# A change to a kernel

A Trainium2 kernel in Tile. Each change is traced through the code before it is run; then its result is given, and at the end why.

## The inputs

From the reference program:

~~~python
D_MODEL = 2048
BATCH = 1
SEQ = 512
DEPTH = 1
HEAD_DIM = 128
N_MIX_HEADS = D_MODEL // HEAD_DIM
A_HEADS = N_MIX_HEADS // 4
B_HEADS = (N_MIX_HEADS - A_HEADS) // 2
C_HEADS = N_MIX_HEADS - A_HEADS - B_HEADS
A_DK = HEAD_DIM
A_DV = HEAD_DIM
A_W = A_HEADS * A_DK
B_W = B_HEADS * HEAD_DIM
C_W = C_HEADS * HEAD_DIM
MIX_W = A_W + B_W + C_W
IN_SPLITS = [A_W, A_W, A_W, A_W, B_W, B_W, B_W, B_HEADS, C_W, C_W, C_W]
IN_COLS = sum(IN_SPLITS)
A_CHUNK = 64
B_Q_BLOCK = 128
C_BLOCK = 256
C_TOPK = 3
C_Q_BLOCK = 64
D_FF = 5632
CONV_W = 3
PLE_DIM = 256
EPS = 1e-6
TINY = 1e-30
NEG = -1e30
kernel_name = "hymba_style_hgrn2_fox_moba_hybrid"
_drawn_inputs = setup_inputs
def setup_inputs(seed: int = 0) -> dict:
    key = jax.random.key(seed)
    ks = jax.random.split(key, 21)
    f32 = jnp.float32
    def nrm(k, shape, scale):
        return jax.random.normal(k, shape, f32) * scale
    return {
        "x": nrm(ks[0], (BATCH, SEQ, D_MODEL), 1.0),
        "p": nrm(ks[1], (DEPTH, BATCH, SEQ, PLE_DIM), 1.0),
        "attn_norm": 1.0 + nrm(ks[2], (DEPTH, D_MODEL), 0.02),
        "w_in": nrm(ks[3], (DEPTH, D_MODEL, IN_COLS), D_MODEL ** -0.5),
        "fox_bf": nrm(ks[4], (DEPTH, B_HEADS), 0.1),
        "lb_logits": nrm(ks[5], (DEPTH, A_W), 0.1),
        "hgrn_onorm": 1.0 + nrm(ks[6], (DEPTH, A_DV), 0.02),
        "fox_qnorm": 1.0 + nrm(ks[7], (DEPTH, HEAD_DIM), 0.02),
        "fox_knorm": 1.0 + nrm(ks[8], (DEPTH, HEAD_DIM), 0.02),
        "moba_qnorm": 1.0 + nrm(ks[9], (DEPTH, HEAD_DIM), 0.02),
        "moba_knorm": 1.0 + nrm(ks[10], (DEPTH, HEAD_DIM), 0.02),
        "w_out": nrm(ks[11], (DEPTH, MIX_W, D_MODEL), MIX_W ** -0.5),
        "ffn_norm": 1.0 + nrm(ks[12], (DEPTH, D_MODEL), 0.02),
        "w_gate": nrm(ks[13], (DEPTH, D_MODEL, D_FF), D_MODEL ** -0.5),
        "w_up": nrm(ks[14], (DEPTH, D_MODEL, D_FF), D_MODEL ** -0.5),
        "conv_w": nrm(ks[15], (DEPTH, CONV_W, D_FF), CONV_W ** -0.5),
        "conv_b": nrm(ks[16], (DEPTH, D_FF), 0.01),
        "w_down": nrm(ks[17], (DEPTH, D_FF, D_MODEL), D_FF ** -0.5),
        "ple_norm": 1.0 + nrm(ks[18], (DEPTH, D_MODEL), 0.02),
        "w_ple_gate": nrm(ks[19], (DEPTH, D_MODEL, D_MODEL), D_MODEL ** -0.5),
        "w_ple_proj": nrm(ks[20], (DEPTH, PLE_DIM, D_MODEL), PLE_DIM ** -0.5),
    }
def setup_inputs(seed=0):
    import zlib
    import numpy as np
    out = dict(_drawn_inputs(seed))
    spreads = {}
    factors = {'attn_norm': 4.015,
     'fox_bf': 4.382,
     'hgrn_onorm': 8.0,
     'fox_qnorm': 8.0,
     'fox_knorm': 8.0,
     'moba_qnorm': 8.0,
     'moba_knorm': 8.0,
     'ffn_norm': 11.855,
     'conv_b': 32.2,
     'ple_norm': 200.0,
     'p': 8.0,
     'w_ple_gate': 8.0,
     'w_ple_proj': 8.0}
    for name, (base, spread) in spreads.items():
        noise = np.random.default_rng([zlib.crc32(name.encode()), seed]).standard_normal(out[name].shape)
        drawn = base * np.exp(spread * noise) if base else spread * noise
        out[name] = __import__('jax').numpy.asarray(drawn.astype(out[name].dtype))
    for name, factor in factors.items():
        out[name] = (out[name] * factor).astype(out[name].dtype)
    return out
~~~

## The kernel

This version passes the check below. Parts that the changes do not touch are left out, as marked.

~~~python
import math
from contextlib import ExitStack
import concourse.bass as bass
import concourse.tile as tile
from concourse import mybir
from concourse._compat import with_exitstack
from concourse.masks import make_identity
F32 = mybir.dt.float32
F32R = mybir.dt.float32r
I32 = mybir.dt.int32
AF = mybir.ActivationFunctionType
ALU = mybir.AluOpType
AX = mybir.AxisListType
P = 128
T = 512
NT = T // P
D = 2048
KT = D // P
NB = 512
A_H, B_H, C_H = 4, 6, 6
D_FF = 5632
NJ = D_FF // NB
PLE = 256
EPS = 1e-6
TINY = 1e-30
NEG = -1e30
QSCALE = 128 ** -0.5
AQ, AFC, AI, AG = 0, 512, 1024, 1536
BQ, BK, BV, BF_ = 2048, 2816, 3584, 4352
CQ, CK, CV = 4358, 5126, 5894
CHUNK = 1056
class Group:
    def __init__(self, form, w, rows, cols, act, kts, evac, need=None, kpg=4, kpc=2, kgs=None, banks="gggg"):
        self.form, self.w, self.rows, self.cols, self.act = form, w, rows, cols, act
        self.n = sum(n for _, n in cols)
        self.evac = evac
        self.need = need
        self.kgs = kgs or [kts[i : i + kpg] for i in range(0, len(kts), kpg)]
        self.kpc = kpc
        self.banks = banks
        self.ps = None
# ... lines 42 to 48 left out
):
    nc = tc.nc
    PE, ACT, DVE, POOL, SP = nc.tensor, nc.scalar, nc.vector, nc.gpsimd, nc.sync
# ... lines 52 to 54 left out
    wpool = ctx.enter_context(tc.tile_pool(name="wpool", bufs=4))
    pages = ctx.enter_context(tc.tile_pool(name="pages", bufs=69))
    cpool = ctx.enter_context(tc.tile_pool(name="cpool", bufs=1))
    spool = ctx.enter_context(tc.tile_pool(name="spool", bufs=40))
    dpool = ctx.enter_context(tc.tile_pool(name="dpool", bufs=1, space=bass.MemoryType.DRAM))
    gpsum = ctx.enter_context(tc.tile_pool(name="gpsum", bufs=4, space=bass.MemoryType.PSUM))
    mpsum = ctx.enter_context(tc.tile_pool(name="mpsum", bufs=4, space=bass.MemoryType.PSUM))
    bctx = ExitStack()
    bpool = bctx.enter_context(tc.tile_pool(name="bpool", bufs=1))
    ctx.enter_context(tc.manual_schedule())
    xp_ = {}
    def open_xpool():
        bctx.close()
        xp_["p"] = ctx.enter_context(tc.tile_pool(name="xpool", bufs=2, reuse_waits="tile"))
    def xtile(tag):
        return xp_["p"].tile([P, 1024], F32, tag=tag, name=name(tag))
    uid = [0]
    def name(s):
        uid[0] += 1
        return f"{s}_{uid[0]}"
    def page(s="pg", dt=F32):
        return pages.tile([P, NB], dt, tag="pg", name=name(s))
    def small(s="sm"):
        return spool.tile([P, 16], F32, tag="sm", name=name(s))
    def const(shape, s, dt=F32):
        return cpool.tile(shape, dt, tag=s, name=s)
    def mbank():
        return mpsum.tile([P, NB], F32, tag="m", name=name("m"))
# ... lines 83 to 89 left out
    def rsqrt(y, a, n):
        t = small("nt")
        POOL.tensor_tensor(y[:, :n], a[:, :n], neghalf[:, :n], op=ALU.pow)
        POOL.tensor_tensor(t[:, :n], y[:, :n], y[:, :n], op=ALU.mult)
        POOL.tensor_tensor(t[:, :n], t[:, :n], a[:, :n], op=ALU.mult)
        POOL.tensor_scalar(t[:, :n], t[:, :n], -0.5, 1.5, op0=ALU.mult, op1=ALU.add)
        POOL.tensor_tensor(y[:, :n], y[:, :n], t[:, :n], op=ALU.mult)
    groups = []
    bg = []
    later = []
    def tick():
        for g in list(bg):
            try:
                next(g)
            except StopIteration:
                bg.remove(g)
    def after(gen):
        def g():
            yield
            yield from gen
        bg.append(g())
    def drain(*gens):
        for g in gens:
            while g in bg:
                try:
                    next(g)
                except StopIteration:
                    bg.remove(g)
    chunks = []
    wstate = {"dma": 0, "split": 0, "pre": 0, "raws": 0}
    def raw_tile():
        wstate["raws"] += 1
        return wpool.tile([P, CHUNK], F32, tag="raw", name=name("raw"), bufs=3)
    def split_into(c, src, m):
        h = wpool.tile([P, CHUNK], F32R, tag="wh", name=name("wh"), bufs=4)
        l = wpool.tile([P, CHUNK], F32R, tag="wl", name=name("wl"), bufs=4)
        c.h_, c.l_ = h[:, :m], l[:, :m]
        ACT.copy(c.h_, src)
        DVE.tensor_tensor(c.l_, src, c.h_.bitcast(F32), op=ALU.subtract)
    class Chunk:
        raw_need = 1
        look = 3
        early = False
        def clear(self):
            return True
        def __init__(self, g, kts):
            self.g, self.kts, self.nk = g, kts, len(kts)
# ... lines 137 to 148 left out
        def pre(self):
            pass
        def split(self):
            m = self.nk * self.g.n
            split_into(self, self.raw[:, :m], m)
            self.raw = None
            wstate["raws"] -= 1
    class Pair:
        def __init__(self, w, ct, done):
            self.w, self.ct, self.done = w, ct, done
        def block(self, t, r, c):
            n0 = (self.ct + c) * P
            v = self.w.rearrange("(m r p) n -> r p m n", r=2, p=P)[r]
            SP.dma_start(t[:, :1024].rearrange("p (m n) -> p m n", m=8), v[:, :, n0 : n0 + P])
    OPERAND = dict(P1="A11", P2="A12", P3="S4", P4="A22", P5="S1", P6="S2", P7="S3")
# ... lines 164 to 166 left out
        def clear(self):
            return True
        def __init__(self, pair, kind):
            self.pair, self.kind = pair, kind
            self.raw_need = 1 if kind in ("P1", "P5", "P2") else 0
# ... lines 172 to 180 left out
                p_.b22 = xtile("b22")
# ... lines 182 to 201 left out
        def split(self):
            p_ = self.pair
            src = dict(
                P1=lambda: p_.b11, P2=lambda: p_.b21, P3=lambda: p_.b22, P4=lambda: p_.t2, P5=lambda: p_.t1,
                P6=lambda: p_.t2, P7=lambda: p_.t3,
            )[self.kind]()
            split_into(self, src[:, :1024], 1024)
    class Half:
        look = 4
        def __init__(self, c, kind, h, after):
            self.c, self.kind, self.h, self.after = c, kind, h, after
            self.raw_need = 1 if kind in ("P5", "P2") else 0
            self.early = (c.c, kind, h) != (0, "P5", 1)
            self.ready = False
        def clear(self):
            return self.after is None or self.after.ready
        def block(self, t, r, s):
            n0 = self.c.c * NB + s * 256
            v = self.c.w.rearrange("(m r p) n -> r p m n", r=2, p=P)[r][:, 4 * self.h : 4 * self.h + 4, n0 : n0 + 256]
            SP.dma_start(t[:, :1024].rearrange("p (m n) -> p m n", m=4), v)
# ... lines 222 to 230 left out
                g.b22[h] = xtile("b22")
# ... lines 232 to 235 left out
        def pre(self):
            g, h, n = self.c, self.h, 1024
            if self.kind == "P5":
                DVE.tensor_tensor(g.b1[h], g.b12[h][:, :n], g.b1[h], op=ALU.subtract)
            elif self.kind == "P6":
                DVE.tensor_tensor(g.b1[h], g.b22[h], g.b1[h], op=ALU.subtract)
            elif self.kind == "P7":
                DVE.tensor_tensor(g.b12[h][:, :n], g.b22[h], g.b12[h][:, :n], op=ALU.subtract)
            elif self.kind == "P4":
                DVE.tensor_tensor(g.b1[h], g.b21[h][:, :n], g.b1[h], op=ALU.subtract)
                wstate["raws"] -= 1
        def split(self):
            g, h = self.c, self.h
            src = dict(P2=g.b21, P7=g.b12, P3=g.b22).get(self.kind, g.b1)[h]
            split_into(self, src[:, :1024], 1024)
            self.ready = True
            if self.kind == "P7":
                wstate["raws"] -= 1
    class Columns:
        def __init__(self, w, c):
            self.w, self.c = w, c
            self.b1, self.b12, self.b21, self.b22 = ([None] * 2 for _ in range(4))
            self.s = {}
            self.res = {}
    def advance_dma(upto, must=False):
        while wstate["dma"] < min(upto, len(chunks)):
            c = chunks[wstate["dma"]]
            if wstate["raws"] + c.raw_need > 3 or not c.clear():
                assert not must
                return
            c.dma()
            wstate["dma"] += 1
# ... lines 268 to 279 left out
    def run_group(g, i, kts, cs, nxt):
        last = i == len(g.kgs) - 1
        if g.need:
            g.need(kts)
        advance_split(cs[-1].i + 1)
        nb = len(g.banks)
        if i == 0:
            g.ps = [None] * nb
        for b in range(nb):
            if b < len(nxt):
                advance_split(nxt[b].i + 1)
            if i == 0:
                g.ps[b] = gpsum.tile([P, NB], F32, tag="g", name=name("g")) if g.banks[b] == "g" else mbank()
            ps = g.ps[b]
            n = min(g.n, NB)
            cc, t = b // 4, b % 4
            for c in cs:
                vh = c.h_.rearrange("p (k n) -> p k n", k=c.nk)
                vl = c.l_.rearrange("p (k n) -> p k n", k=c.nk)
                for k, kt in enumerate(c.kts):
                    ah, al = g.act(kt)
                    st = i == 0 and kt == kts[0]
                    sp = last and kt == kts[-1]
                    if g.form == 1:
                        wh, wl = vh[:, k, b * P : b * P + P], vl[:, k, b * P : b * P + P]
                        PE.matmul(ps, wh, ah, start=st, stop=False)
                        PE.matmul(ps, wh, al, start=False, stop=False)
                        PE.matmul(ps, wl, ah, start=False, stop=sp)
                    else:
                        o = ps[:, :n]
                        th, tl = ah[:, t * P : t * P + P], al[:, t * P : t * P + P]
                        ch, cl = vh[:, k, cc * NB : cc * NB + n], vl[:, k, cc * NB : cc * NB + n]
                        PE.matmul(o, th, ch, start=st, stop=False)
                        PE.matmul(o, th, cl, start=False, stop=False)
                        PE.matmul(o, tl, ch, start=False, stop=sp)
            while later:
                later.pop(0)()
            if last:
                later.append(lambda g=g, b=b, ps=ps: g.evac(b, ps))
            tick()
        if last:
            g.ps = None
    def run_product(c, ks):
        p_, kind = c.pair, c.kind
        if c.need:
            c.need(ks)
        advance_split(products[0, "P1"].i + 4 if ks[-1] < 7 else c.i + 3)
        m = T // 2
        if ks[0] > 0:
            pass
        elif kind == "P1":
            p_.x = gpsum.tile([P, NB], F32, tag="g", name=name("x"))
        elif kind == "P2":
            p_.y = mbank()
        elif kind == "P5":
            p_.z = mbank()
        ps = dict(P1="x", P6="x", P7="x", P4="x", P2="y", P5="z", P3="z")[kind]
        ps = getattr(p_, ps)[:, :m]
        st = kind in ("P1", "P2", "P5")
        vh = c.h_.rearrange("p (k n) -> p k n", k=8)
        vl = c.l_.rearrange("p (k n) -> p k n", k=8)
        for k in ks:
            ah, al = sop[OPERAND[kind], k]
            PE.matmul(ps, vh[:, k, :], ah, start=st and k == 0, stop=False, skip_group_check=not st)
            PE.matmul(ps, vh[:, k, :], al, start=False, stop=False, skip_group_check=not st)
            PE.matmul(ps, vl[:, k, :], ah, start=False, stop=k == 7, skip_group_check=not st)
            if k == 3:
                tick()
        while later:
            later.pop(0)()
        if ks[-1] == 7:
            later.append(lambda: evac_product(p_, kind))
        tick()
    def evac_product(p_, kind):
        m = T // 2
        x = p_.x[:, :m]
        if kind == "P1":
            s = page("ps")
            p_.s1, p_.s2 = s[:, :m], s[:, m:]
            ACT.copy(p_.s1, x)
        elif kind == "P6":
            ACT.copy(p_.s2, x)
        elif kind == "P2":
            p_.u = [page("pu") for _ in range(2)]
            DVE.tensor_tensor(p_.u[0][:, :m], p_.y[:, :m], p_.s1, op=ALU.add)
        elif kind == "P7":
            ACT.copy(p_.s1, x)
            DVE.tensor_tensor(p_.u[1][:, m:], p_.z[:, :m], p_.s1, op=ALU.add)
        elif kind == "P4":
            ACT.copy(p_.u[0][:, m:], x)
        elif kind == "P3":
            DVE.tensor_tensor(p_.u[1][:, :m], p_.z[:, :m], p_.s2, op=ALU.add)
            p_.done(p_)
    def run_half(c):
        g, kind, h = c.c, c.kind, c.h
        if c.need:
            c.need(h)
        advance_split(c.i + 3)
        if kind == "P7" and h == 0 and g.c == 0:
            while later:
                later.pop(0)()
        if h == 0 and kind == "P1":
            g.x = gpsum.tile([P, NB], F32, tag="g", name=name("x"))
        elif h == 0 and kind == "P2":
            g.y = mbank()
        elif h == 0 and kind == "P5":
            g.z = mbank()
        ps = getattr(g, dict(P1="x", P6="x", P7="x", P4="x", P2="y", P5="z", P3="z")[kind])
        st = kind in ("P1", "P2", "P5")
        vh = c.h_.rearrange("p (k n) -> p k n", k=4)
        vl = c.l_.rearrange("p (k n) -> p k n", k=4)
        end = (g.c, kind, h) == (3, "P4", 1)
        for k, t in [(k, t) for t in range(2) for k in range(4)] if end else [(k, t) for k in range(4) for t in range(2)]:
            ah, al = eop[OPERAND[kind], 4 * h + k]
            o, a = ps[:, t * 256 : t * 256 + 256], slice(t * P, t * P + P)
            f = st and h == 0 and k == 0 and t == 0
            skip = t == 1 or not st
            PE.matmul(o, ah[:, a], vh[:, k, :], start=f, stop=False, skip_group_check=skip)
            PE.matmul(o, ah[:, a], vl[:, k, :], start=False, stop=False, skip_group_check=skip)
            PE.matmul(o, al[:, a], vh[:, k, :], start=False, stop=h == 1 and k == 3, skip_group_check=skip)
            if (k, t) == (1, 1):
                tick()
            if end and k == 3:
                while later:
                    later.pop(0)()
                for _ in finish_ple(g, page("pu"), 1, 0, g.x, [t]):
                    pass
        if end:
            return
        while later:
            later.pop(0)()
        if h == 1:
            later.append(lambda: evac_half(g, kind))
        tick()
    def evac_half(g, kind):
        if kind in ("P1", "P6", "P7"):
            g.s[kind] = page("ps")
            ACT.copy(g.s[kind], g.x)
        if kind in ("P2", "P7", "P3"):
            q, a, th, s = dict(P2=(g.__dict__.get("y"), "P1", 0, 0), P7=(g.z, "P7", 1, 1), P3=(g.z, "P6", 0, 1))[kind]
            u = page("pu")
            DVE.tensor_tensor(u, q, g.s[a], op=ALU.add)
            after(finish_ple(g, u, th, s, u, [0, 1]))
        elif kind == "P4":
            bg.append(finish_ple(g, page("pu"), 1, 0, g.x, [0, 1]))
    eop = {}
    sop = {}
    products = {}
    def run_groups(on_start=None):
        flat = []
        for g in groups:
            if isinstance(g, Half):
                flat.append((g, 0, None, [g]))
                continue
            if isinstance(g, tuple):
                c, ks = g
                if ks[0] == 0:
                    c.i = len(chunks)
                    chunks.append(c)
                flat.append((c, 0, ks, [c]))
                continue
            for i, kts in enumerate(g.kgs):
                cs = []
                for a in range(0, len(kts), g.kpc):
                    c = Chunk(g, kts[a : a + g.kpc])
                    c.i = len(chunks)
                    chunks.append(c)
                    cs.append(c)
                flat.append((g, i, kts, cs))
        chunks[:] = []
        for g, i, kts, cs in flat:
            for c in cs:
                if c not in chunks[-8:]:
                    c.i = len(chunks)
                    chunks.append(c)
        on_start()
        for n, (g, i, kts, cs) in enumerate(flat):
            nxt = flat[n + 1][3] if n + 1 < len(flat) else []
            if isinstance(g, Group) and (g.w is w_ple_proj or nxt and (nxt[0].early or nxt[0].look > 3 or nxt[0].g.w is w_ple_proj)):
                nxt = [c for f in flat[n + 1 : n + 4] for c in f[3]][: 4 - len(cs)]
            if isinstance(g, Product):
                run_product(g, kts)
            elif isinstance(g, Half):
                run_half(g)
            else:
                run_group(g, i, kts, cs, nxt)
        while later:
            later.pop(0)()
        while bg:
            tick()
    def rows_to_columns(parts, t):
        n = sum(r for _, r in parts)
        raw = page("rows")
        POOL.memset(raw[:, :P], 0.0)
        o = 0
        for ap, r in parts:
            SP.dma_start(raw[o : o + r, :P], ap)
            o += r
        for _ in range(10):
            yield
        ps = mbank()
        PE.transpose(ps[:, :P], raw[:, :P], ident)
        yield
        DVE.tensor_copy(t, ps[:, :n])
        yield
    def rows(ap, r):
        return ap.rearrange("o (r c) -> (o r) c", c=P) if r > 1 else ap
    xp = [[None] * 4 for _ in range(4)]
    xk = [None] * 4
    def load_xk(kt):
        xk[kt] = page("x").rearrange("p (t c) -> p t c", t=4)
        SP.dma_start(xk[kt], x[:, kt * P : kt * P + P].rearrange("(t p) c -> p t c", p=P))
    def load_x(c):
        for t in range(NT):
            xp[t][c] = page("x")
            SP.dma_start(xp[t][c], x[t * P : t * P + P, c * NB : c * NB + NB])
    g_attn = const([P, KT], "g_attn")
    gains = const([P, 41], "gains")
    def load_g_attn():
        load_xk(0)
        raw = page("ga")
        DVE.memset(raw[:, :P], 0.0)
        ACT.dma_start(raw[:KT, :P], rows(attn_norm, KT))
        ACT.activation(warm, neghalf[:, 0:1], AF.Copy)
        ps = mbank()
        PE.transpose(ps[:, :P], raw[:, :P], ident)
        DVE.tensor_copy(g_attn, ps[:, :KT])
    def load_gains():
        yield
        yield from rows_to_columns(
            [
                (rows(ffn_norm, KT), KT), (rows(ple_norm, KT), KT), (rows(lb_logits, A_H), A_H), (hgrn_onorm, 1),
                (fox_qnorm, 1), (fox_knorm, 1), (moba_qnorm, 1), (moba_knorm, 1),
            ],
            gains,
        )
        yield
        lower_bounds()
        yield
    g_ffn, g_ple, lbl = gains[:, 0:KT], gains[:, KT : 2 * KT], gains[:, 32:36]
    g_on, g_fq, g_fk, g_mq, g_mk = (gains[:, 36 + i : 37 + i] for i in range(5))
    state = {}
    class Act:
        def __init__(self, gain):
            self.gain = gain
            self.h, self.l = [None] * KT, [None] * KT
            self.ss = const([P, 4, 7], name("ss"))
            POOL.memset(self.ss, 0.0)
            self.rstd = const([P, 4], name("rstd"))
            self.rb = None
            self.done = 0
            self.stats = 0
        def get(self, kt):
            return self.h[kt], self.l[kt]
        def turn(self, kt, src):
            c, o = kt // 4, (kt % 4) * P
            ps = mbank()
            for t in range(NT):
                s = src[t][c][:, o : o + P] if c or src is not xp else xk[kt][:, t, :]
                PE.transpose(ps[:, t * P : t * P + P], s, ident)
            self.h[kt], self.l[kt] = page("ah", F32R), page("al", F32R)
            gk = self.gain[:, kt : kt + 1]
            ACT.activation(self.h[kt], ps, AF.Copy, scale=gk)
            DVE.scalar_tensor_tensor(
                self.l[kt], ps, gk, self.h[kt].bitcast(F32), op0=ALU.mult, op1=ALU.subtract
            )
            self.done += 1
        def stat(self, t, c, src):
            junk = page("junk")
            ACT.activation(junk, src[t][c], AF.Square, accum_out=self.ss[:, t, 3 + c : 4 + c])
        def finish(self):
            a = small("a")
            DVE.tensor_reduce(a[:, :4], self.ss, axis=AX.X, op=ALU.add)
            POOL.tensor_scalar(a[:, :4], a[:, :4], 1.0 / D, EPS, op0=ALU.mult, op1=ALU.add)
            rsqrt(self.rstd, a, 4)
            self.stats = 1
        def broadcast(self):
            dg = page("dg")
            for t in range(NT):
                DVE.tensor_scalar(dg[:, t * P : t * P + P], ident, self.rstd[:, t : t + 1], None, op0=ALU.mult)
            for _ in range(2 if self is aT else 6):
                yield
            ps = mbank()
            for t in range(NT):
                PE.matmul(ps[:, t * P : t * P + P], ones, dg[:, t * P : t * P + P], start=True, stop=True)
            self.rb = page("rb") if self is aT else const([P, NB], "rb")
            yield
            DVE.tensor_copy(self.rb, ps)
        def stat_gen(self, src, c):
            for t in range(NT):
                self.stat(t, c, src)
                yield
        def turn_gen(self, src, c):
            yield
            for k in range(4):
                self.turn(4 * c + k, src)
                yield
        def finish_gen(self, rb):
            self.finish()
            yield
            if rb:
                yield from self.broadcast()
                yield
    aT, cT, eT = Act(g_attn), Act(g_ffn), Act(g_ple)
    def need_turned(act):
        def need(kts):
            while act.done <= kts[-1]:
                assert bg
                tick()
        return need
    lb, oml = const([P, A_H], "lb"), const([P, A_H], "oml")
    def lower_bounds():
        m, e, s = small("lbm"), small("lbe"), small("lbs")
        n = A_H
        DVE.tensor_copy(m[:, :n], lbl)
        DVE.tensor_tensor(e[:, :n], lbl, m[:, :n], op=ALU.subtract)
        ACT.activation(e[:, :n], e[:, :n], AF.Exp)
        DVE.reciprocal(s[:, :n], e[:, :n])
        DVE.tensor_tensor(e[:, :n], e[:, :n], s[:, :n], op=ALU.mult)
        DVE.tensor_tensor(lb, e[:, :n], e[:, :n], op=ALU.subtract)
        DVE.tensor_scalar(oml, lb, -1.0, 1.0, op0=ALU.mult, op1=ALU.add)
# ... lines 601 to 604 left out
    def level_masks():
        for h in (1, 2, 4, 8, 16, 32, 64):
# ... lines 607 to 619 left out
            if key == 0:
                state["mi"] = pages.tile([P, NB], I32, tag="pg", name=name("mi"))
# ... lines 622 to 625 left out
    def evac_ai(b, ps):
        a_v[b] = page("av")
        ACT.activation(a_v[b], ps, AF.Copy, scale=aT.rstd[:, b : b + 1])
    def evac_aq(b, ps):
        a_q[b] = page("aq")
        DVE.tensor_tensor(a_q[b], ps, aT.rb, op=ALU.mult)
        ACT.activation(a_q[b], a_q[b], AF.Silu)
# ... lines 633 to 644 left out
    def evac_ag(b, ps):
        a_g[b] = page("ag")
        ACT.activation(a_g[b], ps, AF.Silu, scale=aT.rstd[:, b : b + 1])
# ... lines 648 to 748 left out
    def columns(heads, b0, c0):
        r = []
        for kind, i in heads:
            a = (b0 if kind == "B" else c0) + i * P
            if r and r[-1][0] + r[-1][1] == a:
                r[-1] = (r[-1][0], r[-1][1] + P)
            else:
                r.append((a, P))
        return r
    fox = {}
    def fox_constants():
        fox["bf"] = const([P, B_H], "bf")
        SP.dma_start(fox["bf"], fox_bf.to_broadcast([P, B_H]))
        fox["z"] = const([P, 4, B_H], "foxz")
        yield
    def fox_gates():
# ... lines 765 to 790 left out
        fox["d"] = dpool.tile([B_H, T], F32, tag="fd", name="fd")
# ... lines 792 to 800 left out
    def moba_constants():
        di, dm = pages.tile([P, NB], I32, tag="pg", name="di"), page("dm")
        POOL.iota(di, pattern=[[1, NB]], base=-(NB - P), channel_multiplier=-1)
        POOL.tensor_copy(dm, di)
        POOL.affine_select(
            out=dm, in_=dm, pattern=[[-1, NB]], compare_op=ALU.is_ge, fill=NEG, base=NB - P, channel_multiplier=1
        )
        fox["dm"] = dm
        yield
    def evac_qk(u, key):
        def evac(b, ps):
            t = page("nat")
            ACT.copy(t, ps)
            u.setdefault(key, [None] * 4)[b] = t
            if b == 3:
                g = prep(u, key)
                u["prep" + key] = g
                bg.append(g)
        return evac
    def evac_v(u, lo, n, gates=False, last=True):
        def evac(b, ps):
            v = u.setdefault("v", [None] * 4)
            if v[b] is None:
                v[b] = (page("vh", F32R), page("vl", F32R))
            r = aT.rstd[:, b : b + 1]
# ... lines 826 to 874 left out
            def ev(h=h, ps=ps, kind=kind):
                r = page(key + "T")
                if key == "q":
                    DVE.tensor_scalar(
                        r, ps, g_fq if kind == "B" else g_mq, QSCALE, op0=ALU.mult, op1=ALU.mult
                    )
                else:
                    ACT.activation(r, ps, AF.Copy, scale=g_fk if kind == "B" else g_mk)
                res[h] = r
# ... lines 884 to 891 left out
    def attention(u):
        heads = u["heads"]
        tiles = [(h, i) for h in range(4) for i in range(NT)]
# ... lines 895 to 908 left out
        def split(h):
            parts[h] = []
            for t in (u["qT"][h], u["kT"][h]):
                th, tl = page("th", F32R), page("tl", F32R)
                ACT.copy(th, t)
                DVE.tensor_tensor(tl, t, th.bitcast(F32), op=ALU.subtract)
                parts[h] += [th, tl]
        def gate(h):
            kind, idx = heads[h]
            if kind == "C":
                kb, pen = hv[h]
                qT = u["qT"][h]
                ps = mbank()
                for i in (2, 3):
                    PE.matmul(ps[:, i : i + 1], qT[:, i * P : i * P + P], kb[:, 0:1], start=True, stop=True)
                DVE.tensor_scalar(
                    pen[:, 2:4], ps[:, 2:4], NEG / 2 * QSCALE, NEG, op0=ALU.is_le, op1=ALU.mult
                )
# ... lines 927 to 948 left out
        def scores(n):
            h, i = tiles[n]
            S[n] = mbank()
            w, t = (i + 1) * P, slice(i * P, i * P + P)
            if i == 0:
                PE.matmul(S[n][:, :w], u["qT"][h][:, t], u["kT"][h][:, :w], start=True, stop=True)
            else:
                qh, ql, kh, kl = parts[h]
                PE.matmul(S[n][:, :w], qh[:, t], kh[:, :w], start=True, stop=False)
                PE.matmul(S[n][:, :w], qh[:, t], kl[:, :w], start=False, stop=False)
                PE.matmul(S[n][:, :w], ql[:, t], kh[:, :w], start=False, stop=True)
        def softmax(n):
            h, i = tiles[n]
            w = (i + 1) * P
            b = Pt[n][:, :w]
            s = small("sx")
            DVE.tensor_tensor_reduce(
                out=b, in0=S.pop(n)[:, :w], in1=b, scale=-1.0, scalar=-3.0 * NEG, op0=ALU.add, op1=ALU.min,
                accum_out=s[:, 0:1],
            )
            ACT.activation(b, b, AF.Exp, scale=-1.0, bias=s[:, 0:1], accum_out=s[:, 1:2])
            sums[n] = s
        def normalise(n):
            h, i = tiles[n]
            b, s = Pt[n][:, : (i + 1) * P], sums.pop(n)
            DVE.reciprocal(s[:, 2:3], s[:, 1:2])
            DVE.tensor_scalar(b, b, s[:, 2:3], None, op0=ALU.mult)
        def turn(n):
            h, i = tiles[n]
            Tp[n] = mbank()
            for j in range(i + 1):
                PE.transpose(Tp[n][:, j * P : j * P + P], Pt[n][:, j * P : j * P + P], ident)
            Pt[n] = None
        def turned(n):
            h, i = tiles[n]
            if i == 0:
                pts[h] = [bpool.tile([P, 4, T], F32R, tag=s, name=name(s)) for s in ("pth", "ptl")]
            ph, pl = (t[:, : i + 1, i * P : i * P + P] for t in pts[h])
            src = Tp.pop(n)[:, : (i + 1) * P].rearrange("p (j t) -> p j t", t=P)
            ACT.copy(ph, src)
            DVE.tensor_tensor(pl, src, ph.bitcast(F32), op=ALU.subtract)
# ... lines 990 to 1040 left out
    def split_mix(kts):
        for kt in kts:
            mixh[kt], mixl[kt] = page("mh", F32R), page("ml", F32R)
            ACT.copy(mixh[kt], mix[kt])
            DVE.tensor_tensor(mixl[kt], mix[kt], mixh[kt].bitcast(F32), op=ALU.subtract)
            mix[kt] = None
            yield
    hp = [[None] * 4 for _ in range(4)]
    def load_h(c):
        for t in range(NT):
            hp[t][c] = page("h")
            SP.dma_start(hp[t][c], x[t * P : t * P + P, c * NB : c * NB + NB])
            yield
    def evac_o1(c):
        def evac(b, ps):
            DVE.tensor_tensor(hp[b][c], ps, hp[b][c], op=ALU.add)
        return evac
    def evac_o2(c, lo, n):
        def evac(b, ps):
            v = hp[b][c][:, lo : lo + n]
            DVE.tensor_tensor(v, ps[:, :n], v, op=ALU.add)
            if b == 3:
                ready.extend((4 * c + lo // P) // 2 + i for i in range(n // 256))
                if c == 0:
                    bg.append(operands_all())
                if lo + n == NB:
                    bg.append(stats_store(c))
        return evac
# ... lines 1069 to 1072 left out
    def operands_all():
        for kps in ((0, 1), (2, 3), (4, 5), (6,), (7,)):
            while kps[-1] not in ready:
                yield
            yield from operands(kps, g_ffn, sop)
            state["operands"] = kps[-1]
    def stats_store(c):
        while state["operands"] < 2 * c + 1:
            yield
        for t in range(NT):
            cT.stat(t, c, hp)
            hd[t, c] = dpool.tile([P, NB], F32, tag=name("hd"), name=name("hd"))
            SP.dma_start(hd[t, c], hp[t][c])
            yield
        if c == 3:
            yield from cT.finish_gen(True)
            state["rb"] = 1
    def operands(kps, gain, dst):
        m, n = T // 2, len(kps)
        scarce = n == 1 and kps[0] == 6 and dst is sop
        if n > 1:
            at = [xtile("T").rearrange("p (i t) -> p i t", i=2) for _ in range(2)]
        elif scarce:
            t = xtile("T").rearrange("p (r i t) -> p r i t", r=2, i=1)
            at = [t[:, r, :, :] for r in range(2)]
        else:
            at = [page("at").rearrange("p (i t) -> p i t", i=1) for _ in range(2)]
        for k in range(2 * n):
            kt = 2 * kps[0] + k
            c, o = kt // 4, kt % 4 * P
            ps = mbank()
            for t in range(NT):
                PE.transpose(ps[:, t * P : t * P + P], hp[t][c][:, o : o + P], ident)
            ACT.activation(at[k % 2][:, k // 2, :], ps, AF.Copy, scale=gain[:, kt : kt + 1])
            if k % 2 and n > 1:
                yield
        (a11, a21), (a12, a22) = [(t[:, :, :m], t[:, :, m:]) for t in at]
        while scarce and "mixed" not in state:
            yield
        temps = []
        if scarce:
            t = xtile("b22").rearrange("p (k i t) -> p k i t", k=4, i=1)
            temps = [t[:, k, :, :] for k in range(4)]
        def temp(a, b, op):
            t = temps.pop() if temps else page("st").rearrange("p (i t) -> p i t", i=2)[:, :n, :]
            DVE.tensor_tensor(t, a, b, op=op)
            return t
        def whole(s, key):
            key = s, key, kps[0] // 2, id(dst)
            if key not in spages:
                spages[key] = page(s, F32R).rearrange("p (i t) -> p i t", i=2)
            i = kps[0] % 2
            return spages[key][:, i : i + n, :]
        def high(key, src):
            h = whole("sh", key)
            ACT.copy(h, src)
            return key, src, h
        def low(key, src, h):
            l = whole("sl", key)
            DVE.tensor_tensor(l, src, h.bitcast(F32), op=ALU.subtract)
            for i in range(n):
                dst[key, kps[i]] = h[:, i, :], l[:, i, :]
        pause = [None] * (dst is eop)
        p1 = high("A11", a11)
        s1 = temp(a21, a22, ALU.add)
        p5 = high("S1", s1)
        low(*p1)
        yield from pause
        s2 = temp(s1, a11, ALU.subtract)
        p2 = high("A12", a12)
        low(*p5)
        yield from pause
        low(*p2)
        yield
        p6 = high("S2", s2)
        s3 = temp(a11, a21, ALU.subtract)
        p7 = high("S3", s3)
        low(*p6)
        yield from pause
        s4 = temp(a12, s2, ALU.subtract)
        low(*p7)
        p4 = high("A22", a22)
        yield from pause
        p3 = high("S4", s4)
        low(*p4)
        low(*p3)
        yield
    def need_operands(kind):
        def need(ks):
            while (OPERAND[kind], ks[-1]) not in sop:
                tick()
        return need
    def stats_then(act, c, rb):
        yield from act.stat_gen(hp, c)
        if c == 3:
            yield from act.finish_gen(rb)
    conv = {}
    gg = {}
    hids = [{}, {}, {}]
    def conv_constants():
        r = lambda ap: ap.rearrange("o (r c) -> (o r) c", c=P)
        n = D_FF // P
        conv["w01"], conv["w2b"] = const([P, 2 * n], "cw01"), const([P, 2 * n], "cw2b")
        yield from rows_to_columns([(r(conv_w[0][0:1]), n), (r(conv_w[0][1:2]), n)], conv["w01"])
        yield
        yield from rows_to_columns([(r(conv_w[0][2:3]), n), (r(conv_b), n)], conv["w2b"])
        yield
    def conv_col(k, ct):
        n = D_FF // P
        if k < 2:
            return conv["w01"][:, k * n + ct : k * n + ct + 1]
        return conv["w2b"][:, (k - 2) * n + ct : (k - 2) * n + ct + 1]
    NC = D_FF // P
    curs = [-6] * 3
    gates = {}
    hdd = {}
    steps = []
    def gate_done(p_):
        for i in range(2):
            gates[p_.ct + i] = p_.u[i]
            steps.append(lambda ct=p_.ct + i: gate_norm(ct))
            steps.append(lambda ct=p_.ct + i: gate_conv(ct))
    def up_done(p_):
        for i in range(2):
            steps.append(lambda ct=p_.ct + i, u=p_.u[i]: hidden(ct, u))
    zs = {}
    def gate_norm(ct):
        zs[ct] = page("z")
        g = gates[ct]
        DVE.tensor_tensor(zs[ct], g, cT.rb, op=ALU.mult)
        ACT.activation(g, zs[ct], AF.Identity, scale=conv_col(2, ct), bias=conv_col(3, ct))
    def gate_conv(ct):
        g, z = gates[ct], zs.pop(ct)
        DVE.scalar_tensor_tensor(
            g[:, 1:], z[:, : T - 1], conv_col(1, ct), g[:, 1:], op0=ALU.mult, op1=ALU.add
        )
        DVE.scalar_tensor_tensor(
            g[:, 2:], z[:, : T - 2], conv_col(0, ct), g[:, 2:], op0=ALU.mult, op1=ALU.add
        )
        ACT.activation(g, g, AF.Gelu_apprx_tanh)
    def hidden(ct, u):
        DVE.tensor_tensor(u, gates.pop(ct), u, op=ALU.mult)
        hdd[ct] = dpool.tile([P, T], F32, tag=name("hid"), name=name("hid"))
        def store():
            yield
            SP.dma_start(hdd[ct], u)
            state["stored"] = ct
        after(store())
    def step_all():
        while "rb" not in state:
            yield
        while "down" not in state or steps:
            if steps:
                steps.pop(0)()
            for _ in range(1 if "down" in state else 4):
                yield
    def hid_split(n, kt):
        u = page("hid")
        SP.dma_start(u, hdd[kt])
        for _ in range(4):
            yield
        hh, hl = page("hh", F32R), page("hl", F32R)
        ACT.copy(hh, u)
        yield
        DVE.tensor_tensor(hl, u, hh.bitcast(F32), op=ALU.subtract)
        hids[n][kt] = hh, hl
    def split_all(n):
        for kt in range(NC):
            while kt > curs[n] + (9 if n else 5) or kt not in hdd:
                yield
            bg.append(hid_split(n, kt))
            for _ in range(kt % 2 if n else 3):
                yield
    def load_h2(cs):
        for c in cs:
            for t in range(NT):
                hp[t][c] = page("h")
                SP.dma_start(hp[t][c], hd[t, c])
                yield
    def need_hidden(n, kts):
        curs[n] = max(curs[n], -1)
        while kts[-1] not in hids[n]:
            assert bg
            tick()
        curs[n] = kts[-1]
    hd2 = {}
    state["e"] = -1
    def e_store(c):
        while state["e"] < c:
            yield
        for _ in range(12 if c == 3 else 0):
            yield
        yield from eT.stat_gen(hp, c)
        for t in range(NT):
            hd2[t, c] = dpool.tile([P, NB], F32, tag=name("hd"), name=name("hd"))
            SP.dma_start(hd2[t, c], hp[t][c])
        if c == 3:
            yield from eT.finish_gen(False)
            state["rstd"] = 1
    def evac_down(cs):
        def evac(b, ps):
            c, t = cs[b // 4], b % 4
            DVE.scalar_tensor_tensor(
                hp[t][c], ps, cT.rstd[:, t : t + 1], hp[t][c], op0=ALU.mult, op1=ALU.add
            )
            if t == 3:
                bg.append(e_store(c))
                turns.append(c)
                if c == 1:
                    bg.append(turn_all())
        return evac
    turns = []
    def turn_all():
        for c in range(4):
            while c not in turns:
                yield
            for _ in range(12 if c < 3 else 0):
                yield
            for kps in [(2 * c, 2 * c + 1)] if c < 3 else [(6,), (7,)]:
                for step in operands(kps, g_ple, eop):
                    for _ in range(2 if c < 3 else 1):
                        yield
            state["e"] = c
    ph, pl = [None] * 2, [None] * 2
    pp = {}
    def load_p():
        pt = xtile("b22").rearrange("p (k n) -> p k n", k=2)
        pt = [pt[:, k, :] for k in range(2)]
        for t in range(NT):
            SP.dma_start(pt[t // 2][:, (t % 2) * PLE : (t % 2) * PLE + PLE], p[t * P : t * P + P, :])
        for _ in range(6):
            yield
        for k in range(2):
            ps = mbank()
            for t in range(NT):
                o = (t % 2) * PLE + k * P
                PE.transpose(ps[:, t * P : t * P + P], pt[t // 2][:, o : o + P], ident)
            ph[k], pl[k] = page("ph", F32R), page("pl", F32R)
            ACT.copy(ph[k], ps)
            DVE.tensor_tensor(pl[k], ps, ph[k].bitcast(F32), op=ALU.subtract)
            yield
    ppd = {}
    def evac_pp(c):
        def evac(b, ps):
            t = page("ppe")
            if b % 2 == 0:
                ACT.copy(t, ps)
            else:
                DVE.tensor_copy(t, ps)
            ppd[b, c] = dpool.tile([P, NB], F32, tag=name("ppd"), name=name("ppd"))
            SP.dma_start(ppd[b, c], t)
        return evac
    def load_ple(g, th, s):
        r = []
        for src in (ppd, hd2):
            v = page("pp").rearrange("p (i n) -> p i n", i=2)
            for i in range(2):
                SP.dma_start(v[:, i, :], src[2 * th + i, g.c][:, s * 256 : s * 256 + 256])
            r.append(v)
        g.res[th, s] = r
    def finish_ple(g, u, th, s, src, tiles):
        while "rstd" not in state:
            yield
        q, h = g.res[th, s]
        u, src = (v.rearrange("p (i n) -> p i n", i=2) for v in (u, src))
        for i in tiles:
            b = 2 * th + i
            ACT.activation(u[:, i, :], src[:, i, :], AF.Sigmoid, scale=eT.rstd[:, b : b + 1])
        yield
        v = slice(tiles[0], tiles[-1] + 1)
        DVE.tensor_tensor(u[:, v, :], u[:, v, :], q[:, v, :], op=ALU.mult)
        DVE.tensor_tensor(u[:, v, :], u[:, v, :], h[:, v, :], op=ALU.add)
        yield
        for i in tiles:
            b, n0 = 2 * th + i, g.c * NB + s * 256
            SP.dma_start(out[b * P : b * P + P, n0 : n0 + 256], u[:, i, :])
    allk = list(range(KT))
    krow = lambda kt: kt * P
    need_a = need_turned(aT)
    def once(fn):
        done = []
        def need(kts):
            if not done:
                done.append(1)
                fn()
        return need
    first = [[0], [1], [2], [3], [4, 5], [6, 7], [8, 9, 10, 11], [12, 13, 14, 15]]
    groups.append(Group(2, w_in, krow, [(AI, NB)], aT.get, allk, evac_ai, need=need_a, kgs=first))
    groups.append(Group(1, w_in, krow, [(AQ, NB)], aT.get, allk, evac_aq))
    groups.append(Group(1, w_in, krow, [(AFC, NB)], aT.get, allk, evac_af))
    def evac_ag_last(b, ps):
        evac_ag(b, ps)
        if b == 3:
            state["ag"] = 1
    groups.append(Group(2, w_in, krow, [(AG, NB)], aT.get, allk, evac_ag_last))
    for n, u in enumerate(units):
        heads = u["heads"]
        need = None
        if n == 0:
            need = once(lambda: bg.extend([fox_constants(), moba_constants()]))
        if n == 2:
            vneed = once(lambda: (drain(*state["A"]), bg.append(split_mix([0, 1, 2, 3]))))
        groups.append(Group(2, w_in, krow, columns(heads, BQ, CQ), aT.get, allk, evac_qk(u, "q"), need=need))
        groups.append(Group(2, w_in, krow, columns(heads, BK, CK), aT.get, allk, evac_qk(u, "k")))
        if n == 0:
            groups.append(
                Group(2, w_in, krow, [(BV + 4 * P, 2 * P + B_H)], aT.get, allk, evac_v(u, 256, 256, True, False), kpg=8, kpc=4)
            )
            groups.append(Group(2, w_in, krow, [(CV, 2 * P)], aT.get, allk, evac_v(u, 0, 256), kpg=8, kpc=4))
        else:
            groups.append(
                Group(2, w_in, krow, columns(heads, BV, CV), aT.get, allk, evac_v(u, 0, NB), need=vneed if n == 2 else None)
            )
    units[1]["split"] = units[2]["split"] = True
    mk = lambda kt: (mixh[kt], mixl[kt])
    order1 = [0, 1, 2, 3, 8, 9, 10, 11, 4, 5, 6, 7]
    order2 = [4, 5, 6, 7, 12, 13, 14, 15]
    for c in range(4):
        def need(kts, c=c):
            if c == 0 and kts[0] == 0:
                drain(units[0]["attn"])
                bg.append(split_mix([8, 9, 10, 11]))
                bg.append(load_h(0))
            if c == 0 and kts[0] == 4:
                drain(units[1]["attn"])
            while c == 0 and mixh[kts[-1]] is None:
                tick()
            if c < 3 and kts[0] == 8:
                bg.append(load_h(c + 1))
        o = order1 if c == 0 else order1[:8]
        groups.append(Group(2, w_out, krow, [(c * NB, NB)], mk, o, evac_o1(c), need=need))
    for c, lo, n in ((0, 0, NB), (1, 0, NB), (2, 0, NB), (3, 0, NB // 2), (3, NB // 2, NB // 2)):
        def need(kts, c=c, lo=lo):
            if c == 0:
                drain(units[2]["attn"])
                open_xpool()
                bg.append(conv_constants())
            elif lo and kts[0] == 12:
                state["mixed"] = 1
        o = order2[4:] if c == 0 else order2
        groups.append(
            Group(2, w_out, krow, [(c * NB + lo, n)], mk, o, evac_o2(c, lo, n), need=need, kpc=2 if n == NB else 4)
        )
    pairs = []
    for q in range(NC // 2):
        pairs.append(Pair(w_gate, 2 * q, gate_done))
        pairs.append(Pair(w_up, 2 * q, up_done))
    order = [(0, k, range(7)) for k in ("P1", "P5", "P2")] + [(0, k, [7]) for k in ("P1", "P5")]
    order += [(0, "P6"), (0, "P2", [7]), (0, "P7"), (1, "P1"), (0, "P4"), (0, "P3")]
    for r in range(1, len(pairs)):
        if r < len(pairs) - 1:
            order += [(r, "P5"), (r, "P6"), (r, "P2"), (r, "P7"), (r + 1, "P1"), (r, "P4"), (r, "P3")]
        else:
            for kind in ("P5", "P6", "P2", "P7"):
                order.insert(-1, (r, kind))
            order += [(r, "P4"), (r, "P3")]
    for r, kind, *ks in order:
        if (r, kind) not in products:
            c = products[r, kind] = Product(pairs[r], kind)
            c.need = None
            if r == 0:
                c.need = need_operands(kind)
            if (r, kind) == (1, "P1"):
                c.need = lambda ks: bg.append(step_all())
            if (r, kind) == (len(pairs) - 1, "P7"):
                def begin_down(ks):
                    curs[0] = -1
                    bg.append(split_all(0))
                c.need = begin_down
        groups.append((products[r, kind], list(ks[0]) if ks else list(range(8))))
    def proj(c, banks):
        def need(kts):
            while pl[1] is None:
                tick()
        return Group(
            2, w_ple_proj, krow, [(c * NB, NB)], lambda kt: (ph[kt], pl[kt]), [0, 1], evac_pp(c), need=need, banks=banks
        )
    for n, cs in enumerate(((0, 1), (2,), (3,))):
        def need(kts, n=n, cs=cs):
            if kts[0] == 0:
                state["down"] = 1
            if cs[0] == 2 and kts[0] == 4:
                bg.append(load_p())
            if kts[0] == (24 if n else NC - 4):
                bg.append(load_h2(cs))
            if n < 2 and kts[0] == NC - 4 * (n + 1):
                bg.append(split_all(n + 1))
            need_hidden(n, kts)
        two = len(cs) > 1
        if cs[0] == 3:
            groups.append(proj(0, "mmmm"))
        groups.append(
            Group(2, w_down, krow, [(cs[0] * NB, len(cs) * NB)], hids[n].__getitem__, list(range(NC)), evac_down(cs),
                  need=need, kpg=2 if two else 4, kpc=1 if two else 2, banks="mmmmgggg" if two else "gggg")
        )
    for c in (1, 2, 3):
        groups.append(proj(c, "gggg"))
    cols = [Columns(w_ple_gate, c) for c in range(4)]
    order = [(0, "P1", 0), (0, "P2", 0), (0, "P5", 0), (0, "P1", 1), (0, "P5", 1), (0, "P6", 0), (0, "P6", 1)]
    order += [(0, "P7", 0), (0, "P7", 1), (0, "P2", 1)]
    for c in range(4):
        if c:
            order += [(c, k, h) for k, h in (
                ("P5", 0), ("P5", 1), ("P6", 0), ("P6", 1), ("P2", 0), ("P7", 0), ("P7", 1), ("P2", 1)
            )]
        if c == 3:
            order += [(c, "P3", 0), (c, "P3", 1), (c, "P4", 0), (c, "P4", 1)]
        else:
            order += [(c, "P4", 0), (c, "P4", 1), (c, "P3", 0), (c, "P3", 1)]
            order[-2:-2] = [(c + 1, "P1", 0), (c + 1, "P1", 1)]
    halves = {}
    when = {("P6", 1): (1, 1), ("P7", 0): (0, 0), ("P4", 0): (1, 0), ("P3", 0): (0, 1)}
    for c, kind, h in order:
        last = dict(P1=(c - 1, "P4", h), P3=(c, "P7", h), P6=(c - 1, "P3", h)).get(kind)
        k = halves[c, kind, h] = Half(cols[c], kind, h, halves.get(last))
        def need(h, c=c, kind=kind):
            while (OPERAND[kind], 4 * h + 3) not in eop:
                tick()
            if (kind, h) in when:
                load_ple(cols[c], *when[kind, h])
        k.need = need
        groups.append(k)
    def start():
        load_g_attn()
        advance_dma(1)
        load_xk(1)
        advance_dma(2)
        load_xk(2)
        advance_dma(3)
        load_xk(3)
        advance_split(1)
        aT.turn(0, xp)
        def stat_k(kt):
            sq = page("sq")
            ACT.activation(sq, xk[kt].rearrange("p t c -> p (t c)"), AF.Square)
            DVE.tensor_reduce(aT.ss[:, :, kt], sq.rearrange("p (t c) -> p t c", t=4), axis=AX.X, op=ALU.add)
        plan = {}
        def at(n, fn, *args):
            plan.setdefault(n, []).append((fn, args))
        for i in (1, 2, 3):
            at(4 * i - 3, aT.turn, i, xp)
            at(4 * i - 3, load_x, i)
        for i in range(4):
            at(12 + 2 * i, aT.turn, 4 + i, xp)
            at(13 + 2 * i, stat_k, i)
        for i in range(8):
            at(20 + i, aT.turn, 8 + i, xp)
        for i, n in enumerate((20, 21, 22, 23, 24, 24, 25, 25, 26, 26, 27, 27)):
            at(n, aT.stat, i % 4, 1 + i // 4, xp)
        def first_steps():
            for n in range(28):
                for fn, args in plan.get(n, ()):
                    fn(*args)
                yield
            yield from aT.finish_gen(True)
            yield from level_masks()
        bg.append(first_steps())
        bg.append(load_gains())
    run_groups(start)
_INS = ['x', 'p', 'attn_norm', 'w_in', 'fox_bf', 'lb_logits', 'hgrn_onorm', 'fox_qnorm', 'fox_knorm',
        'moba_qnorm', 'moba_knorm', 'w_out', 'ffn_norm', 'w_gate', 'w_up', 'conv_w', 'conv_b', 'w_down',
        'ple_norm', 'w_ple_gate', 'w_ple_proj']
_OUTS = [((1, 512, 2048), 'float32')]
def kernel(**inputs):
    import numpy as _np
    import concourse.bacc as _bacc
    import concourse.tile as _tile
    from concourse import mybir as _mybir
    from concourse.bass_utils import run_bass_kernel_spmd as _run
    nc = _bacc.Bacc("TRN2", target_bir_lowering=False, num_devices=1)
    arrays, args = {}, []
    for name in _INS:
        a = _np.ascontiguousarray(inputs[name])
        arrays[f"in_{name}_dram"] = a
        args.append(nc.dram_tensor(f"in_{name}_dram", a.shape, _mybir.dt.from_np(a.dtype), kind="ExternalInput").ap())
    for i, (shape, dtype) in enumerate(_OUTS):
        dt = _mybir.dt.from_np(_np.dtype(dtype))
        args.append(nc.dram_tensor(f"out_{i}_dram", shape, dt, kind="ExternalOutput").ap())
    with _tile.TileContext(nc) as tc:
        hybrid_layer_kernel(tc, *args)
    r = _run(nc, [arrays], core_ids=[0])
    got = tuple(r.results[0][f"out_{i}_dram"] for i in range(len(_OUTS)))
    return got[0]
~~~

## The check

Each version is built for the chip and then run in the instruction-level simulator with its race detector on. The run must end, and the outputs must be finite and agree with the reference within bounds. A version can fail by a data race, a semaphore race, a deadlock, NaN or inf, wrong values, a read of memory that it has not written, or a refusal by the build. The simulator fills memory that was never written with NaN and refuses most reads of bytes that still belong to an earlier tile. Tile gives a tile its slot at its first write; tiles of one tag take their slots in the order in which the code first writes them, while other ready work may be reordered; a deadlock over slots is found when the kernel is built.

## Change 1, to the kernel above

~~~diff
--- before.py
+++ after.py
@@ -446,6 +446,7 @@
                     chunks.append(c)
                     cs.append(c)
                 flat.append((g, i, kts, cs))
+        splice(flat)
         chunks[:] = []
         for g, i, kts, cs in flat:
             for c in cs:
@@ -1260,7 +1261,7 @@
     def e_store(c):
         while state["e"] < c:
             yield
-        for _ in range(12 if c == 3 else 0):
+        for _ in range(20 if c == 3 else 0):
             yield
         yield from eT.stat_gen(hp, c)
         for t in range(NT):
@@ -1459,14 +1460,18 @@
                 bg.append(split_all(n + 1))
             need_hidden(n, kts)
         two = len(cs) > 1
-        if cs[0] == 3:
-            groups.append(proj(0, "mmmm"))
         groups.append(
             Group(2, w_down, krow, [(cs[0] * NB, len(cs) * NB)], hids[n].__getitem__, list(range(NC)), evac_down(cs),
                   need=need, kpg=2 if two else 4, kpc=1 if two else 2, banks="mmmmgggg" if two else "gggg")
         )
-    for c in (1, 2, 3):
+    final = groups[-1]
+    for c in (2, 3):
         groups.append(proj(c, "gggg"))
+    def splice(flat):
+        at = [n for n, (g, i, kts, cs) in enumerate(flat) if g is final]
+        for c, n in ((1, at[7]), (0, at[3])):
+            g = proj(c, "mmmm")
+            flat.insert(n, (g, 0, [0, 1], [Chunk(g, [0, 1])]))
     cols = [Columns(w_ple_gate, c) for c in range(4)]
     order = [(0, "P1", 0), (0, "P2", 0), (0, "P5", 0), (0, "P1", 1), (0, "P5", 1), (0, "P6", 0), (0, "P6", 1)]
     order += [(0, "P7", 0), (0, "P7", 1), (0, "P2", 1)]
~~~

### Trace

1. The diff, hunk by hunk.
 - `run_groups`: `splice(flat)` runs before `chunks[:] = []`; it alters the order of chunks (tags `raw`, `wh`, `wl`).
 - `e_store`: the wait for c == 3 goes from 12 to 20 yields; it touches `hp[t][3]` (tag `pg`), `hd2`, `eT.ss` and `state["rstd"]`.
 - Down projection: `proj(0)` no longer precedes the last `w_down` group. After that group only `proj(2)` and `proj(3)` remain, on tag `g`. `proj(1)` and `proj(0)` are inserted among the final group's entries, on tag `m`.

2. Are the splice's indices right? The final group has 44 k-tiles with `kpg` 4, so `at` has 11 entries. The insertion at `at[7]` comes first, and `at[3]` lies below it, so neither index is stale. The closure reads `final`, which is bound before `run_groups(start)`. Each inserted entry has i = 0 and kts [0, 1]; `proj` yields one kgs entry, so `last` is true. The second loop over `flat` sets `c.i` in the new order. This closes.

3. Do the `wh`/`wl` slots (4 each) suffice? At final i = 2, `nxt[0].g.w is w_ple_proj` holds, so `nxt` is cut to `4 - len(cs)` = 2: the proj chunk and the first chunk of i = 3. That is 2 + 2 = 4. At the proj entry, 1 + 3 = 4. At i = 3 the second split at b = 1 takes the proj chunk's slot, whose matmuls are already emitted. The bodies of `advance_split` and `dma` are partly left out; nothing printed conflicts.

4. PSUM: the final group holds four `g` banks while the spliced projection takes `m` banks. Its bank b is evacuated while bank b + 1 is being processed. Between two such banks one step of `operands` takes two `m` tiles, both read at once by `ACT.activation`. The most is 1 + 2 + 1 = 4. The accumulation groups are in separate banks, so the Trainium skill's rule that a starting matmul clears the written-bits of its whole bank does no harm here. `ph`/`pl` are awaited by `while pl[1] is None`. This closes.

5. Does the longer wait in `e_store(3)` keep pages too long? `pages` has `bufs=69`. Call T1 the first tick after the last `evac_down`, which is flushed in bank 0 of `proj(2)` and runs `bg.append(e_store(c))` and `turns.append(c)`.
 - `turn_all` comes earlier in `bg`. For c = 3 it runs `operands` for (6,) and (7,), each with six yields (four pauses and two plain yields), one tick apiece: T1 to T6 and T7 to T12.
 - At T13 `state["e"] = 3`; `e_store(3)`, later in the list, sees it in that same tick.
 - Twenty yields fill T13 to T32. `stat_gen` takes T33 to T36. The stores of `hp[t][3]` are emitted at T37, and `state["rstd"]` is set at T38.

6. The halves on the same clock. `proj(2)` ticks T1 to T4 and `proj(3)` T5 to T8. Each half of column 0 ticks twice, once at (1,1) and once at its end. Column 0 gives: P1h0 T9–10, P2h0 11–12, P5h0 13–14, P1h1 15–16, P5h1 17–18, P6h0 19–20, P6h1 21–22, P7h0 23–24, P7h1 25–26, P2h1 27–28, P4h0 29–30. The `need` loops add no ticks: (A11, 7) exists from T7, (S1, 7) from T8, and the others by T12. So P4h0 is emitted before the `hp[t][3]` stores at T37.

7. Live pages. `whole` keeps one page per (`sh` or `sl`, key, pair): 2 × 7 keys × 4 pairs = 56. They are read through column 3, so all stay live. `hp[0..3][3]` add 4, making 60. The `at` and `st` pages end at T12, and `ph`/`pl` end with `proj(3)`.
 - P1 evacuation in P5h1: `g.s["P1"]`, 61.
 - `load_ple` at P6h1 for (1,1): two, 63.
 - `load_ple` at P7h0 for (0,0): two, 65. The flush there runs the P6 evacuation: `g.s["P6"]`, 66.
 - P7 evacuation in P2h1: `g.s["P7"]` and `u`, 68; the add's read ends `g.s["P7"]`, 67. `finish_ple` on this `u` waits at `while "rstd" not in state`.
 - `load_ple` at P4h0 for (1,0): two, 69.
 - The flush in P4h0 runs the P2 evacuation: `u = page("pu")`, then `DVE.tensor_tensor(u, q, g.s[a], ...)`. This is the 70th page.

8. Can one of the 69 be released by something already emitted? The 56 operand pages are read by later columns' matmuls. The four `hp` pages await the square activations at T33 to T36 and stores at T37. The six result pages and the P7 `u` await `finish_ple`, hence T38. `g.s["P6"]` is read by the P3 evacuation, later still. `g.s["P1"]` is read by the very add that needs the slot. Could the order of first writes rescue it? Tiles of one tag are first written in code order, and the T33 squares write `page("junk")`, a later tile of the same tag. They come behind the blocked `u`. The stores emitted at T37 could by themselves release nothing, because the squares read the same `hp` pages. The cycle is closed: `u` waits for a page, the pages wait for the squares, and the squares' `junk` waits behind `u`.

9. Does the same count condemn the version before the change? There three projections follow the final group, so the halves start at T13 and P4h0 falls at T33–34. With 12 yields the stats are at T25 to T28 and the stores at T29. The four `hp` pages are released before P4h0, so the count there is 66 at most. The clock agrees with the passing kernel. The change moves the stores 8 ticks later and the halves 4 ticks earlier, turning a margin of about 4 ticks into a shortfall of about 7.

10. Other effects of the delay: `hd2[t, 3]` is read only by column 3's `load_ple`, well after T37, and column 0's `g.x` has four `g` slots to wait in. Neither fails by itself.

11. Ranking: the splice, the weight slots and the PSUM banks close. The page pool needs a 70th slot while no emitted instruction can free one, on every schedule that keeps the tag's order. The forecast is a deadlock over slots, found when the kernel is built. The remaining uncertainty lies in the left-out lines of `advance_split`, `pre` and `operands`, which would have to tick or free pages to alter the count.

Verdict before the run: it deadlocks (chance of passing: 7 in 100).

### Result

The version deadlocked.

~~~text
DeadlockException: Deadlock detected!
Tile pu_3693_22316 (needed by I-22317, InstTensorTensor from kernel.py::421) is waiting for a slot of tag 'pg' of pool 'pages' (bufs=69); all of that tag's slots are held by h_3476_21321, h_3482_21344, h_3491_21373, h_3496_21396, pp_3669_22140, pp_3670_22143, pp_3673_22174, pp_3674_22177, pp_3688_22280, pp_3689_22283, ps_3665_22107, ps_3677_22185, pu_3687_22278, sh_3110_19892, sh_3112_19896, sh_3121_19938, sh_3142_20028, sh_3144_20032, sh_3160_20088, sh_3167_20126, sh_3273_20561, sh_3275_20565, sh_3285_20609, sh_3303_20694, sh_3305_20698, sh_3314_20727, sh_3322_20741, sh_3425_21123, sh_3427_21 [cut]
Tile b22_3699_22352 (needed by I-22353, InstDMACopy from kernel.py::221) is waiting for a slot of tag 'b22' of pool 'xpool' (bufs=2); all of that tag's slots are held by b22_3684_22248, b22_3685_22250.
If the tiles on a line above must be live at the same time, raise bufs= for their tag or give some of them another tag.
  line 1556, in kernel: with _tile.TileContext(nc) as tc:
~~~

## Trying a fix

Steps 5 to 8 found it. `pu_3693` from line 421 is P2's `u`; the printed `pg` holders are four `h`, six `pp`, two `ps` and `pu_3687`, 13 beside step 7's 56 operand pages, whose `sh` list is cut. The 20 yields must shrink.

~~~diff
--- before.py
+++ after.py
@@ -1262,5 +1262,5 @@
         while state["e"] < c:
             yield
-        for _ in range(20 if c == 3 else 0):
+        for _ in range(8 if c == 3 else 0):
             yield
         yield from eT.stat_gen(hp, c)
~~~

With 8 yields the squares fall at T21 to T24 and the stores at T25, four ticks before P4h0 begins. Each `junk` finds room: at most 66 pages are held beside it. The four `hp` pages then go free, so P2's `u` is at most the 66th page. That is the spacing of the passing version relative to the halves. The waiting `b22` should follow once column 0 proceeds. The risk left is a later fault from the splice that this deadlock hid. Chance of passing: 88 in 100.

The patched version passed the check.

The run confirms that with 8 yields the build finds slots for every page and the outputs agree; it does not confirm the hand counts, and the patched version was not run on a chip. The patch cures the fault. It keeps the splice and gives up the longer delay. "The 20 yields must shrink" is too strong: the message itself offers raising `bufs=`, if space allows.

## Why change 1 failed

Tile writes tiles of one tag first in code order, so work that frees pages and itself takes a page of that tag must be emitted before the first write that can get no slot without it. Before the change, `range(12 if c == 3 else 0)` and the three projections after the final group kept the squares and stores ahead of column 0's P4 half. With `range(8 if c == 3 else 0)` they are ahead of it again, and the pool stays at 69.

On a chip. The build stops while the instructions are being ordered, so no program exists and nothing reaches a chip.

The trace in hindsight. The deciding steps were 7 and 8, and the printed holders match their count. One remark is false: step 11 counts `operands` among the left-out lines, but its body is printed in full; the forecast does not depend on that. Step 9's "66 at most" for the earlier version is a hand count, not run. The patched version settles that the splice, weight slots and banks of steps 2 to 4 pass the check with 8 yields. Step 3 leaned on the left-out lines of `advance_split` and `dma`, and step 11 on those of `advance_split` and `pre`; the message shows no effect of them on the page count. The blocked `b22` tile was not foreseen; it is likely a consequence, since the patch leaves that tag alone and passes. The trace named no second fault.

To carry over. When a generator's delay is lengthened or the work beside it shortened in a kernel with one shared page tag, count the live pages at each later first write. Where the pool is full, check that some page is freed by work that does not itself wait behind that write, for example through a tile of the same tag or through a dependency.
